# A change to a kernel

A Trainium2 kernel in raw Bass. Each change is traced through the code before it is run; then its result is given, and at the end why.

## The inputs

From the reference program:

~~~python
D_MODEL = 1024
BATCH = 1
SEQ = 512
DEPTH = 2
N_MIXERS = 4
RMS_EPS = 1e-6
LN_EPS = 1e-5
SSD_EXPAND = 2
SSD_D_INNER = SSD_EXPAND * D_MODEL
SSD_HEAD_DIM = 64
SSD_N_HEADS = SSD_D_INNER // SSD_HEAD_DIM
SSD_N_GROUPS = 8
SSD_HEADS_PER_GROUP = SSD_N_HEADS // SSD_N_GROUPS
SSD_D_STATE = 128
SSD_CONV = 4
SSD_CHUNK = 128
SSD_BC_DIM = SSD_N_GROUPS * SSD_D_STATE
SSD_CONV_DIM = SSD_D_INNER + 2 * SSD_BC_DIM
SSD_IN_DIM = SSD_D_INNER + SSD_CONV_DIM + SSD_N_HEADS
CONF_WIDTH = D_MODEL
CONF_KERNEL = 31
LRU_WIDTH = 1280
LRU_BLOCK = 256
LRU_N_BLOCKS = LRU_WIDTH // LRU_BLOCK
LRU_CONV = 4
LRU_C = 8.0
SGU_CHUNK = 128
SGU_FFN = 4 * D_MODEL
SGU_HALF = SGU_FFN // 2
SGU_GROUPS = 8
SGU_GROUP_DIM = SGU_HALF // SGU_GROUPS
FFN_HIDDEN = 2816
FFN_CONV = 3
_first_inputs = first_inputs
_narrow_inputs = first_inputs
DEPTH_2 = 1
MEM_LEN = 256
MLA_HEADS = 8
QK_NOPE = 64
QK_ROPE = 32
V_HEAD = 64
Q_LORA = 256
KV_LORA = 256
ROPE_THETA = 10000.0
Q_BLOCK = 128
S5_GROUP_CH = 16
def setup_inputs(seed=0):
    out = dict(first_inputs(seed))
    for name, value in second_inputs(seed + 1).items():
        if name != "x":
            out[name + "_2"] = value
    return out
def setup_inputs(seed=0):
    import zlib
    import numpy as np
    out = dict(_drawn_inputs(seed))
    spreads = {}
    factors = {}
    for name, (base, spread) in spreads.items():
        noise = np.random.default_rng([zlib.crc32(name.encode()), seed]).standard_normal(out[name].shape)
        drawn = base * np.exp(spread * noise) if base else spread * noise
        out[name] = __import__('jax').numpy.asarray(drawn.astype(out[name].dtype))
    for name, factor in factors.items():
        out[name] = (out[name] * factor).astype(out[name].dtype)
    return out
~~~

## The kernel

This version passes the check below. Parts that the changes do not touch are left out, as marked.

~~~python
from contextlib import ExitStack
import numpy as np
# ... lines 3 to 8 stand in the diff
ACT = mybir.ActivationFunctionType
AX = mybir.AxisListType
P = 128
T = 512
D = 1024
NK = D // P
TC = T // P
NSLOT = 2
NBANK = 4
SLOT = 8 * 512
PAD = 3
D_INNER, HEADS, CONV_DIM = 2048, 32, 4096
FFN, FFN_TILES = 2816, 22
# ... lines 22 to 29 left out
class Count:
    def __init__(self, start=0):
        self.s, self.dyn, self.per, self.s0 = start, 0, 0, 0
    @property
    def v(self):
        return self.s + self.dyn
    def inc(self, k=1):
        self.s += k
    def enter(self, i, per):
        self.s0, self.per, self.dyn = self.s, per, i * per
    def leave(self, n):
        assert self.s - self.s0 == self.per, (self.s - self.s0, self.per)
        self.s, self.dyn = self.s0 + n * self.per, 0
# ... lines 43 to 48 left out
class Params:
    def __init__(self):
        self.rows, self.base, self.n = [], {}, 0
    def add(self, name, ap):
        n = ap.shape[0]
# ... lines 54 to 57 left out
            self.rows.append((self.n // P, self.n % P, k, ap[done:done + k, :]))
            done += k
            self.n += k
# ... lines 61 to 66 stand in the diff
          "c_out_b", "d_in_w", "d_in_b", "d_ln_g", "d_ln_b", "d_sp_w", "d_sp_b", "d_out_w", "d_out_b")
def shape_constants():
    k = np.zeros((P, 68), np.float32)
# ... lines 70 to 76 left out
def build(nc, A, out):
    ctx = ExitStack()
# ... lines 79 to 84 stand in the diff
        par.add("norm_mix", A["norm_mix"].rearrange("l (n p) -> (l n) p", p=P))
        par.add("norm_ffn", A["norm_ffn"].rearrange("l (n p) -> (l n) p", p=P))
# ... lines 87 to 102 left out
        ident = sb("ident", [P, P])
        ones = sb("ones", [P, P])
        tri = sb("tri", [P, P])
        stri = sb("stri", [P, P])
# ... lines 107 to 120 stand in the diff
            if dt == BF16:
                n = (n + 1) // 2
            a = top[0]
            top[0] += n
            assert top[0] <= ARENA, (top[0], ARENA)
            ap = arena[:, a:a + n]
            if dt != F32:
                ap = ap.bitcast(dt)
            if len(shape) == 2:
                ap = ap.rearrange("p (a b) -> p a b", b=shape[1])
# ... lines 131 to 136 stand in the diff
            return col(pcol, par.base[name] + i)
        tp = [ctx.enter_context(nc.psum_tensor(f"tp{i}", [P, T], F32)) for i in range(NBANK)]
        mp = [ctx.enter_context(nc.psum_tensor(f"mp{i}", [P, T], F32)) for i in range(4)]
        w_ready = [sem(f"w_ready{r}") for r in range(NSLOT)]
        tile_done = sem("tile_done")
        tile_evac = sem("tile_evac")
# ... lines 143 to 151 left out
        ln_ready = sem("ln_ready")
        dve_chain = sem("dve_chain")
# ... lines 154 to 159 stand in the diff
        xtok = carve(TC, D)
        top[0] = 0
        acc = [carve(T) for _ in range(NBANK)]
        yT = carve(16, T)
        xg = [carve(2, T) for _ in range(2)]
        bg = [carve(T) for _ in range(2)]
        cg = [carve(T) for _ in range(2)]
# ... lines 167 to 171 left out
        ea = [carve(T) for _ in range(4)]
        sg = [carve(T) for _ in range(4)]
        cts = carve(4, T)
        st = [carve(256) for _ in range(3)]
        acsm = [carve(T) for _ in range(2)]
# ... lines 177 to 181 left out
        dtx = carve(TC * HEADS)
        dtk = carve(TC * HEADS)
# ... lines 184 to 192 stand in the diff
        glu_b = [carve(T) for _ in range(2)]
        cv = carve(NK, T)
        xc = sq
        lnsq = carve(NK, T)
        top[0] = NBANK * T
# ... lines 198 to 207 left out
        second_top = top[0]
# ... lines 209 to 212 left out
        top[0] = second_top
        attnT = carve(4, T)
        qh = [carve(T) for _ in range(2)]
        kh = [carve(T) for _ in range(2)]
        vh = [carve(TC, 64) for _ in range(2)]
        rq = carve(T)
        pb = [carve(T) for _ in range(3)]
        pt = [carve(T) for _ in range(2)]
# ... lines 221 to 225 left out
        wuq = uT[:, 0:3, :].rearrange("p a b -> p (a b)").rearrange("p (k n) -> p k n", n=768)
        wrot = uT[:, 3, :].rearrange("p (k h n) -> p k h n", k=2, n=32)
        wukv = uT[:, 4:8, :].rearrange("p a b -> p (a b)").rearrange("p (k n) -> p k n", n=1024)
        S5T = 16
        top[0] = second_top
# ... lines 231 to 242 left out
        zr = [carve(T) for _ in range(2)]
        zi = [carve(T) for _ in range(2)]
        cbig = sq[:, 0:2, :].rearrange("p a (b c) -> p a b c", c=P)
        ctr = sq[:, 2, :].rearrange("p (a b) -> p a b", b=P)
# ... lines 247 to 253 left out
        top[0] = NBANK * T
# ... lines 255 to 270 left out
        top[0] = 0
# ... lines 272 to 305 left out
        top[0] = 0
# ... lines 307 to 312 left out
        top[0] = 0
# ... lines 314 to 318 left out
        att = [{k: sem(f"{n}_{k}") for k in ("scores", "masked", "exped", "normed", "turned", "evac", "pv", "out")}
# ... lines 320 to 369 left out
        def _(sp):
            tiles = Count()
            state = {"slots": 0, "last": 0}
            def slot(n_tiles, parts):
                r = state["slots"] % NSLOT
                if state["slots"] >= NSLOT:
                    sp.wait_ge(tile_done, tiles.v - state["last"])
                for dst, src in parts(wring[r]):
                    sp.dma_start(dst, src).then_inc(w_ready[r], 16)
# ... lines 379 to 381 left out
            def loop(n, slots_per, tiles_per, body):
                sp.wait_ge(tile_done, tiles.s - state["last"])
# ... lines 384 to 390 left out
            def thirds(w, k, c0, n):
                def parts(ring):
# ... lines 393 to 398 left out
            def two_cols(w, c0, c1, n):
                def parts(ring):
# ... lines 401 to 407 left out
            def group_cols(w, g):
                def parts(ring):
# ... lines 410 to 479 left out
            def quarter(w, k, c0, n):
                def parts(ring):
# ... lines 482 to 486 left out
            def glu_cols(w, c0, c1, n):
                def parts(ring):
# ... lines 489 to 497 left out
            for two in range(2):
                half = slice(64 * two, 64 * two + 64)
                ld = A["s5_log_dt_2"][0].rearrange("(j two) -> two j", two=2)
                sp.dma_start(ldt[half, :], ld[two, :].partition_broadcast(64), allow_slow_non_contiguous=True).then_inc(in3, 16)
                for dst, name in ((bre, "s5_b_re_2"), (bim, "s5_b_im_2")):
                    v = A[name][0].rearrange("(j two) p h -> two p j h", two=2)
                    sp.dma_start(dst[half, :, :], v[two]).then_inc(in3, 16)
# ... lines 505 to 529 left out
            def load_expert(e, b):
# ... lines 531 to 535 left out
                for a, z in ((0, 3), (3, 6), (6, 8)):
                    sp.dma_start(dst[:, a:z, :], gu[:, a:z, :]).then_inc(w_ready[b], 16)
# ... lines 538 to 546 left out
            sp.wait_ge(tile_done, tiles.v)
# ... lines 548 to 573 left out
        def _(pool):
            ph = Count()
            chain = Count()
            def link(ins):
                chain.inc()
                ins.then_inc(pool_chain, 1)
                pool.wait_ge(pool_chain, chain.v)
# ... lines 581 to 607 left out
            for n in range(2 * TC):
                pool.wait_ge(tile_evac, TOK_TILES + 2 * n + 2)
# ... lines 610 to 640 left out
            with pool.Fori(0, NE // 4 - 2) as i:
# ... lines 642 to 648 left out
            with pool.If(crowded > CAP):
                with pool.Fori(0, 3) as bb:
                    with pool.Fori(0, NE) as e:
# ... lines 652 to 660 left out
        def _(pe):
            ph = Count()
# ... lines 663 to 668 stand in the diff
                slots.inc()
                return wring[r]
            def y_square(y):
                pe.wait_ge(sq_ready, nsq.v + 1)
                nc.tensor.matmul(mp[0][:], ones[:], acc[y % NBANK][:], start=y == 0, stop=y == 15).then_inc(ysq_used, 1)
                nsq.inc()
            def tile(mms, lo=0, hi=P, n=T):
                b = tp[tiles.s % NBANK]
                if tiles.s >= NBANK:
                    pe.wait_ge(tile_evac, tiles.v - NBANK + 1)
                for k, (w, x) in enumerate(mms):
                    ins = nc.tensor.matmul(b[lo:hi, 0:n], w, x, start=k == 0, stop=k == len(mms) - 1)
                ins.then_inc(tile_done, 1)
                tiles.inc()
            def turn(srcs):
                b = tp[tiles.s % NBANK]
                if tiles.s >= NBANK:
                    pe.wait_ge(tile_evac, tiles.v - NBANK + 1)
                for k, src in enumerate(srcs):
                    m = src.shape[0]
                    n = src.shape[1]
                    ins = nc.tensor.transpose(b[0:n, k * P:k * P + m], src, ident[0:m, 0:m])
                ins.then_inc(tile_done, 1)
                tiles.inc()
            def proj(k, xs, n_tiles):
                w = slot_wait()
# ... lines 695 to 700 stand in the diff
                    tile([(w[:, kk, m * P:(m + 1) * P], xs[:, kk, :]) for kk in range(NK)])
            def sum_squares(k, src, bank):
                for kk in range(k):
                    pe.wait_ge(sq_ready, nsq.v + 1)
                    ins = nc.tensor.matmul(mp[bank][:, 0:src.shape[2]], ones[:], src[:, kk, :], start=kk == 0, stop=kk == k - 1)
# ... lines 706 to 708 left out
            def sum_plain(k, src, bank):
                for kk in range(k):
                    ins = nc.tensor.matmul(mp[bank][:, 0:src.shape[2]], ones[:], src[:, kk, :], start=kk == 0, stop=kk == k - 1)
# ... lines 712 to 763 left out
            sum_squares(NK, sq, 0)
            phase_end(pe, "pe", ph)
            pe.wait_ge(misc_in, 16 * 5)
            for c in range(TC):
                for k in range(NK):
                    ins = nc.tensor.matmul(mp[0][:, c * HEADS:(c + 1) * HEADS], uT[:, k, c * P:(c + 1) * P], wdt[:, k, :],
# ... lines 770 to 781 left out
            def project_group():
                w = slot_wait()[:, :].rearrange("p (k n) -> p k n", n=512)
                for m in range(4):
                    tile([(w[:, k, m * P:(m + 1) * P], uT[:, k, :]) for k in range(NK)])
            pe.nop().then_inc(core["pe"], GPER["pe"])
            project_group()
            with pe.Fori(0, 3) as i:
                tiles.enter(i, 8)
                slots.enter(i, 2)
                ssd_group(2 * i, 0, project_group)
                ssd_group(2 * i + 1, 1, project_group)
            tiles.leave(3)
            slots.leave(3)
            ssd_group(6, 0, project_group)
# ... lines 796 to 813 stand in the diff
                phase_end(pe, "pe", ph)
# ... lines 815 to 833 stand in the diff
            phase_end(pe, "pe", ph)
            for s in range(4):
                proj_pairs(uT)
            phase_end(pe, "pe", ph)
# ... lines 838 to 844 stand in the diff
            phase_end(pe, "pe", ph)
            proj(NK, hT, 4)
            pe.wait_ge(in2, 16 * 11)
            for half in range(2):
                tile([(wkr[:, k, 32 * half:32 * half + 32], hT[:, k, :]) for k in range(NK)], lo=64, hi=96)
            for s in range(5):
                proj(NK, hT, 4)
            phase_end(pe, "pe", ph)
            sum_squares(2, sq, 0)
            phase_end(pe, "pe", ph)
            sum_squares(2, sq, 0)
            phase_end(pe, "pe", ph)
            def head_proj(h):
                tile([(wuq[:, k, 96 * h:96 * h + 96], hq[:, k, :]) for k in range(2)], hi=96)
                tile([(wrot[:, k, h, :], hq[:, k, :]) for k in range(2)], lo=64, hi=96)
                tile([(wukv[:, k, P * h:P * h + 64], hkv[:, k, :]) for k in range(2)], hi=64)
                b = tp[tiles.s % NBANK]
                pe.wait_ge(tile_evac, tiles.v - NBANK + 1)
# ... lines 863 to 866 left out
                ins.then_inc(tile_done, 1)
# ... lines 868 to 930 left out
            for s in range(2):
                w = slot_wait()[:, :].rearrange("p (k n) -> p k n", n=1024)
# ... lines 933 to 947 left out
            w = slot_wait()[:, :].rearrange("p (k n) -> p k n", n=512)
            for m in range(4):
                tile([(w[:, k, m * P:(m + 1) * P], mT[:, k, :]) for k in range(NK)], n=256)
            w = slot_wait()[:, :].rearrange("p (k n) -> p k n", n=512)
# ... lines 952 to 972 left out
            pe.wait_ge(glu_ready, 2 + 2 * FFN_TILES + 8 + 8 + 2)
# ... lines 974 to 1009 left out
            def m_gu(n, b, w_value):
                pe.wait_ge(w_ready[b], w_value)
# ... lines 1012 to 1033 left out
            def m_step(e, k):
                b = k % 2
                half = (e - b) // 2 if isinstance(e, int) else None
                turn_no = half if half is not None else (loop_i * 2 + 2 + k // 2)
# ... lines 1038 to 1049 left out
            with pe.Fori(0, NE // 4 - 2) as loop_i:
# ... lines 1051 to 1056 left out
            with pe.If(crowded > CAP):
                with pe.Fori(0, 3) as bb:
                    with pe.Fori(0, NE) as e:
# ... lines 1060 to 1070 left out
        def _(act):
            ph = Count()
            tiles = Count()
            nsq, nstat, nstd = Count(), Count(), Count()
            nconv, nsilu, nxc, nln, nglu = Count(), Count(), Count(), Count(), Count()
            chain = Count()
            def link(ins):
                chain.inc()
                ins.then_inc(act_chain, 1)
                act.wait_ge(act_chain, chain.v)
            def take(dst, func=ACT.Copy, bias=None, lo=0, hi=P, n=T, scale=1.0):
                act.wait_ge(tile_done, tiles.v + 1)
                b = tp[tiles.s % NBANK]
                kw = {} if bias is None else {"bias": bias}
                nc.scalar.activation(dst, b[lo:hi, 0:n], func, scale=scale, **kw).then_inc(tile_evac, 1)
                tiles.inc()
            def take_raw(func=ACT.Copy, bias=None):
                act.wait_ge(conv_ready, nconv.v + 1)
# ... lines 1089 to 1094 stand in the diff
                    nsq.inc()
            def root(bank, width, eps, n=T):
                act.wait_ge(stat_ready, nstat.v + 1)
# ... lines 1098 to 1100 left out
            def layer_norm(k, centred, centred_sq, out_, func, bias, n=T):
                nstat.inc()
                for kk in range(k):
                    act.wait_ge(xc_ready, nxc.v + 1)
                    nc.scalar.activation(centred_sq[:, kk, :], centred[:, kk, :], ACT.Square).then_inc(sq_ready, 1)
# ... lines 1106 to 1108 left out
                for kk in range(k):
                    act.wait_ge(ln_ready, nln.v + 1)
                    nc.scalar.activation(out_[:, kk, :], centred[:, kk, :], func, bias=bias(kk))
                    nln.inc()
            def ssd_rows(g, js):
                for j in js:
                    nc.scalar.activation(acsm[j % 2][0:HEADS, :], acsT[0:HEADS, :], ACT.Copy,
                                         scale=col(ident[0:HEADS, :], 4 * g + j)).then_inc(core["act"], 1)
            def ssd_group(g, b, feed):
# ... lines 1118 to 1120 left out
                for ct in range(2):
# ... lines 1122 to 1124 left out
                    nc.scalar.activation(dst, src, ACT.Copy).then_inc(core["act"], 1)
                act.wait_ge(core["pe"], pe0 + 3)
                nc.scalar.activation(btk, mp[2][:].rearrange("p (c n) -> p c n", n=P), ACT.Copy).then_inc(core["act"], 1)
# ... lines 1128 to 1142 left out
            squares(NK, hT, sq)
# ... lines 1144 to 1154 left out
            def take_group(g, b, first=False):
# ... lines 1156 to 1158 left out
                for q in range(5):
                    if q < 4:
                        take_raw()
                    if q >= 1:
                        act.wait_ge(conv_ready, NBANK + nsilu.v + 1)
                        nc.scalar.activation(dst[q - 1], acc[q - 1][:], ACT.Silu).then_inc(silu_ready, 1)
                        nsilu.inc()
# ... lines 1166 to 1168 left out
            with act.Fori(0, 3) as i:
                for c in (tiles, nconv, nsilu):
                    c.enter(i, 8)
                ssd_group(2 * i, 0, lambda: take_group(2 * i + 1, 1))
                ssd_group(2 * i + 1, 1, lambda: take_group(2 * i + 2, 0))
            for c in (tiles, nconv, nsilu):
                c.leave(3)
# ... lines 1176 to 1184 stand in the diff
                    if y >= NBANK:
                        act.wait_ge(ysq_used, y - NBANK + 1)
                    nc.scalar.activation(acc[y % NBANK][:], yT[:, y, :], ACT.Square).then_inc(sq_ready, 1)
                    nsq.inc()
# ... lines 1189 to 1196 stand in the diff
                root(0, D, 0)
                phase_end(act, "act", ph)
                def pair(p):
                    take_raw()
                    take_raw()
                    act.wait_ge(conv_ready, NBANK - 1 + nconv.v)
                    act.wait_ge(glu_ready, nglu.v + 1)
# ... lines 1204 to 1222 stand in the diff
            root(0, D, 0)
            phase_end(act, "act", ph)
            for j in range(NK):
                act.wait_ge(glu_ready, nglu.v + 1)
                take(glu_a[j % 2][:], ACT.Identity, bias=pc("pw1_b", j))
# ... lines 1228 to 1237 stand in the diff
            root(0, D, 0)
            phase_end(act, "act", ph)
            for dst in (hq[:, 0, :], hq[:, 1, :], hkv[:, 0, :], hkv[:, 1, :]):
                take(dst)
            take(kro[64:96, :], lo=64, hi=96)
            take(krr[64:96, :], lo=64, hi=96)
# ... lines 1244 to 1250 left out
            squares(2, hq, sq)
            root(0, 256, 0)
            for n, dst in enumerate((sinT, cosT)):
# ... lines 1254 to 1256 left out
            squares(2, hkv, sq)
            root(0, 256, 0)
            phase_end(act, "act", ph)
            def head_take(h):
# ... lines 1261 to 1263 left out
                take(qh[b][0:96, :], hi=96)
                if h >= 1:
                    act.wait_ge(head_q, h)
                take(rq[64:96, :], lo=64, hi=96)
                take(kh[b][0:64, :], hi=64)
                take(vh[b].rearrange("p a b -> p (a b)"), n=256)
                nc.scalar.activation(kh[b][64:96, :], kro[64:96, :], ACT.Copy).then_inc(sin_ready, 1)
            def attention(s, n_items, blocks, scale, probs, turned, nmx, rsm, after):
                for n in range(n_items + 2):
# ... lines 1273 to 1279 left out
                    if m >= 0:
# ... lines 1281 to 1283 left out
                        nc.scalar.activation(turned[m % 2][:, 0:blocks(m) * P], mp[2][:, 0:blocks(m) * P], ACT.Copy)\
# ... lines 1285 to 1322 left out
            for m in range(NK):
                act.wait_ge(glu_ready, nglu.v + 1)
# ... lines 1325 to 1354 left out
            for j in range(2):
                act.wait_ge(glu_ready, nglu.v + 1)
# ... lines 1357 to 1371 left out
            def m_silu(n, b):
                wait(moe["gu"], n + 1)
                wait(moe["act"], n)
                nc.scalar.activation(silg, tp[b][:, 0:256], ACT.Silu).then_inc(moe["silu"], 1)
            def m_xT(n, b):
                wait(moe["turned"], n + 1)
                wait(moe["gu"], n - 1)
                for half in range(2):
                    ins = nc.scalar.activation(xeT[b][:, 4 * half:4 * half + 4, :],
                                               tp[2 + half][:].rearrange("p (k n) -> p k n", n=P), ACT.Copy)
                ins.then_inc(moe["xT"], 1)
            def m_actT(n):
                wait(moe["actturned"], n + 1)
                wait(moe["down"], n)
                nc.scalar.activation(actET, mp[0][:, 0:256].rearrange("p (k n) -> p k n", n=P), ACT.Copy).then_inc(moe["actT"], 1)
            def m_y0(n, b):
                wait(moe["down"], n + 1)
                wait(moe["scattered"], 16 * n - 16)
                nc.scalar.activation(ye[b][:, 0:512], mp[2][:], ACT.Copy).then_inc(moe["y0"], 1)
# ... lines 1391 to 1400 left out
            with act.Fori(0, NE // 4 - 2) as i:
# ... lines 1402 to 1407 left out
            with act.If(crowded > CAP):
                with act.Fori(0, 3) as bb:
                    with act.Fori(0, NE) as e:
# ... lines 1411 to 1423 left out
        def _(dve):
            ph = Count()
            chain = Count()
            tiles = Count()
            nconv, nsilu, nstat, nstd, nglu = Count(), Count(), Count(), Count(), Count()
            V = nc.vector
            def link(ins):
# ... lines 1431 to 1436 stand in the diff
                link(V.reciprocal(rinv[:, 0:n], std[:, 0:n]))
                for kk in range(k):
                    ins = V.scalar_tensor_tensor(dst[:, kk, :], src[:, kk, :], gain(kk), rinv[:, 0:n], ALU.mult, ALU.mult)
                    if last is not None:
                        ins.then_inc(last, 1)
            def layer_norm(k, src, centred, gain, n=T):
# ... lines 1443 to 1445 left out
                for kk in range(k):
                    V.tensor_tensor(centred[:, kk, :], src[:, kk, :], rinv[:, 0:n], ALU.subtract).then_inc(xc_ready, 1)
                nstat.inc()
                norm_scale(k, centred, centred, gain, last=ln_ready, n=n)
            def convolve(taps, w, bias, dst):
                r = raw[tiles.s % NBANK]
                dve.wait_ge(tile_evac, tiles.v + 1)
# ... lines 1453 to 1458 left out
                nconv.inc()
                ins.then_inc(conv_ready, 1)
            def residual(m, scale=None):
                r = raw[tiles.s % NBANK][:, PAD:PAD + T]
                dve.wait_ge(tile_evac, tiles.v + 1)
                h = at(hT, m)
                if scale is None:
                    ins = V.tensor_tensor(h, h, r, ALU.add)
                else:
                    ins = V.scalar_tensor_tensor(h, h, scale, r, ALU.mult, ALU.add)
                tiles.inc()
                nconv.inc()
                ins.then_inc(conv_ready, 1)
            def conv_group(g):
                for q in range(4):
                    c = 2 * g + q if q < 2 else (16 + g if q == 2 else 24 + g)
                    dve.wait_ge(silu_ready, nsilu.v + 1)
                    convolve(4, lambda t: pc("a_conv_w", 32 * t + c), pc("a_conv_b", c), acc[q][:])
                    nsilu.inc()
            def ssd_group(g, b, feed):
# ... lines 1479 to 1516 left out
                for ct in range(2):
                    dve.wait_ge(core["pe"], pe0 + 12 + ct)
                    V.scalar_tensor_tensor(at(yT, 2 * g + ct), xg[b][:, ct, :], col(dskc, 2 * g + ct), mp[ct][:],
# ... lines 1520 to 1526 left out
            norm_scale(NK, hT, uT, lambda k: pc("norm_mix", k))
# ... lines 1528 to 1549 left out
            V.tensor_tensor(dend, mp[2][:, 0:P], acs, ALU.subtract).then_inc(dend_ready, 1)
# ... lines 1551 to 1555 left out
            with dve.Fori(0, 3) as i:
                tiles.enter(i, 8), nconv.enter(i, 8), nsilu.enter(i, 8)
                chain.enter(i, 24)
                ssd_group(2 * i, 0, lambda: conv_group(2 * i + 1))
                ssd_group(2 * i + 1, 1, lambda: conv_group(2 * i + 2))
            tiles.leave(3), nconv.leave(3), nsilu.leave(3), chain.leave(3)
# ... lines 1562 to 1568 stand in the diff
                tiles.inc()
                nconv.inc()
# ... lines 1571 to 1578 stand in the diff
                norm_scale(NK, hT, uT, lambda k: pc("norm_ffn", layer * NK + k))
                phase_end(dve, "dve", ph)
                def pair(p, b):
                    for half in range(2):
                        c = p + FFN_TILES * half
                        if half == 0:
                            dve.wait_ge(silu_ready, NBANK + nsilu.v - 1)
                        convolve(3, lambda t: pc("f_conv_w", (layer * 3 + t) * 2 * FFN_TILES + c),
                                 pc("f_conv_b", layer * 2 * FFN_TILES + c), acc[(2 * b + half) % NBANK][:])
                    dve.wait_ge(silu_ready, NBANK + nsilu.v + 1)
                    nsilu.inc()
# ... lines 1590 to 1608 stand in the diff
            nstat.inc()
            norm_scale(NK, hT, uT, lambda k: pc("norm_mix", NK + k))
# ... lines 1611 to 1613 left out
            for j0 in range(0, NK, 2):
                pair = (j0, j0 + 1)
                for j in pair:
                    dve.wait_ge(tile_evac, tiles.v + 2)
                    tiles.inc(2)
                    V.tensor_tensor(hg[:, j, CONF_TAPS - 1:], glu_a[j % 2][:], glu_b[j % 2][:], ALU.mult).then_inc(glu_ready, 1)
                    nglu.inc()
                dve.wait_ge(glu_ready, 2 + nglu.v)
                for t in range(CONF_TAPS):
                    for j in pair:
# ... lines 1624 to 1627 left out
                        else:
                            dve.wait_ge(dve_chain, chain.v - 1)
                            ins = V.scalar_tensor_tensor(cv[:, j, :], x, w, cv[:, j, :], ALU.mult, ALU.add)
# ... lines 1631 to 1640 stand in the diff
            norm_scale(NK, hT, hT, lambda k: pc("norm_final", k))
            phase_end(dve, "dve", ph)
            tiles.inc(4 + 2 + 20)
            def reduce_angle(r, a, n, shift):
                link(V.tensor_scalar(n, a, 1.0 / TWO_PI, shift, ALU.mult, ALU.add))
                link(V.tensor_scalar(n, n, ROUND, ROUND, ALU.add, ALU.subtract))
# ... lines 1647 to 1712 left out
            for m in range(NK):
                r = raw[tiles.s % NBANK][:, PAD:PAD + T]
                dve.wait_ge(tile_evac, tiles.v + 1)
# ... lines 1716 to 1747 left out
            for dst, a, b, op in ((bda, bre, bim, ALU.subtract), (bdb, bim, bre, ALU.add)):
                link(V.tensor_tensor(btmp, b, wide(11), ALU.mult))
                link(V.tensor_tensor(y5.rearrange("p (a b) -> p a b", b=32)[:, :, 0:16], a, wide(10), ALU.mult))
                for two in range(2):
                    half = slice(64 * two, 64 * two + 64)
# ... lines 1753 to 1761 left out
            def phases(j):
# ... lines 1763 to 1769 left out
                for n, (dst, shift) in enumerate(dsts):
                    ins = V.tensor_tensor(dst, wtb[n], dst, ALU.subtract).then_inc(s5_ph, 1)
# ... lines 1772 to 1776 left out
            for j in range(S5T):
# ... lines 1778 to 1781 left out
                dve.wait_ge(tile_evac, tiles.v + 2)
# ... lines 1783 to 1809 left out
            for m in range(NK):
                dve.wait_ge(tile_evac, tiles.v + 2)
# ... lines 1812 to 1841 left out
            for j in range(2):
                dve.wait_ge(tile_evac, tiles.v + 2)
# ... lines 1844 to 1851 left out
            for m in range(NK):
                dve.wait_ge(tile_evac, tiles.v + 1)
                r = raw[tiles.s % NBANK][:, PAD:PAD + T]
                V.scalar_tensor_tensor(sq[:, m, :], hT[:, m, :], ALPHA, r, ALU.mult, ALU.add).then_inc(conv_ready, 1)
# ... lines 1856 to 1923 left out
            def m_act(n, b, q):
                wait(moe["silu"], n + 1)
                wait(moe["actturned"], n)
                V.scalar_tensor_tensor(actE, tp[b][:, 256:512], swt[q], silg, ALU.mult, ALU.mult).then_inc(moe["act"], 1)
# ... lines 1928 to 1997 left out
~~~

## The check

Each version is built for the chip and then run in the instruction-level simulator with its race detector on. The run must end, and the outputs must be finite and agree with the reference within bounds. A version can fail by a data race, a semaphore race, a deadlock, NaN or inf, wrong values, a read of memory that it has not written, or a refusal by the build. The simulator fills memory that was never written with NaN and refuses most reads of bytes that still belong to an earlier tile.

## Change 1, to the kernel above

~~~diff
--- before.py
+++ after.py
@@ -3,6 +3,7 @@
 import concourse.bass as bass
 from concourse import mybir
 F32 = mybir.dt.float32
+F32R = mybir.dt.float32r
 BF16 = mybir.dt.bfloat16
 I32 = mybir.dt.int32
 ALU = mybir.AluOpType
@@ -61,6 +62,9 @@
     @property
     def blocks(self):
         return -(-self.n // P)
+def halves(k, n):
+    cut = -(-k // 2) * n
+    return (0, cut), (cut, k * n)
 def rows_of(ap):
     return ap.rearrange("(n p) -> n p", p=P)
 UNUSED = ("c_in_w", "c_in_b", "c_conv_w", "c_conv_b", "c_ga_w", "c_ga_b", "c_gx_w", "c_gx_b", "c_lambda", "c_out_w",
@@ -79,6 +83,10 @@
     with ctx:
         def sb(name, shape, dt=F32):
             return ctx.enter_context(nc.sbuf_tensor(name, shape, dt))
+        def sb2(name, shape):
+            with nc.sbuf_tensor(name + "_r", shape, F32R) as r:
+                pass
+            return sb(name, shape), r
         def sem(name):
             return ctx.enter_context(nc.semaphore(name))
         par = Params()
@@ -107,14 +115,14 @@
         kc = sb("kc", [P, 4])
         pcol = sb("pcol", [P, NPB * P])
         hT = sb("hT", [P, NK, T])
-        uT = sb("uT", [P, NK, T])
-        sq = sb("sq", [P, NK, T])
-        wring = [sb(f"wring{r}", [P, SLOT]) for r in range(NSLOT)]
+        uT, uT_r = sb2("uT", [P, NK, T])
+        sq, sq_r = sb2("sq", [P, NK, T])
+        wring, wlo = zip(*[sb2(f"wring{r}", [P, SLOT]) for r in range(NSLOT)])
         raw = [sb(f"raw{r}", [P, PAD + T]) for r in range(NBANK)]
         std = sb("std", [P, T])
         rinv = sb("rinv", [P, T])
         ARENA = 27900
-        arena = sb("arena", [P, ARENA])
+        arena, arena_r = sb2("arena", [P, ARENA])
         top = [0]
         def carve(*shape, dt=F32, at_=None):
             n = int(np.prod(shape))
@@ -131,6 +139,11 @@
             elif len(shape) == 3:
                 ap = ap.rearrange("p (a b c) -> p a b c", b=shape[1], c=shape[2])
             return ap
+        def carve_r(*shape):
+            a = top[0]
+            ap = carve(*shape)
+            r = arena_r[:, a:top[0]]
+            return ap, r if len(shape) == 1 else r.rearrange("p (a b) -> p a b", b=shape[1])
         def pcols(name, i, n=1):
             return cols(pcol, par.base[name] + i, n)
         def pc(name, i=0):
@@ -154,6 +167,10 @@
         act_chain = sem("act_chain")
         pool_chain = sem("pool_chain")
         conv_ready = sem("conv_ready")
+        whi_ready = sem("whi_ready")
+        wlo_ready = sem("wlo_ready")
+        xhi_ready = sem("xhi_ready")
+        xlo_ready = sem("xlo_ready")
         silu_ready = sem("silu_ready")
         out_sem = sem("out_sem")
         pk = carve(NPB, P)
@@ -184,9 +201,21 @@
         dA = carve(TC * HEADS)
         acs = carve(TC * HEADS)
         dend = carve(TC * HEADS)
+        top[0] = ARENA - NSLOT * SLOT
+        flat = lambda b: b[:].rearrange("p a b -> p (a b)")
+        whi = [carve_r(SLOT) for _ in range(NSLOT)]
+        wdhi = [(flat(uT), flat(uT_r)), (flat(sq), flat(sq_r))]
+        u_lo, u_hi = (uT, uT_r), (sq, sq_r)
+        top[0] = NBANK * T + 16 * T
+        yhi = carve_r(16, T)
+        top[0] = NBANK * T
+        y_lo = carve_r(16, T)
         top[0] = NBANK * T
         ffa = carve(FFN_TILES, T)
         sgate = [carve(T) for _ in range(2)]
+        ffhi = carve_r(FFN_TILES, T)
+        top[0] = NBANK * T
+        ff_lo = carve_r(FFN_TILES, T)
         top[0] = NBANK * T
         hg = carve(NK, T + CONF_TAPS - 1)
         glu_a = [carve(T) for _ in range(2)]
@@ -663,6 +692,7 @@
             tiles = Count()
             slots = Count()
             nsq, nstat = Count(), Count()
+            nw, nx = Count(), Count()
             def slot_wait():
                 r = slots.s % NSLOT
                 pe.wait_ge(w_ready[r], 48 * (slots.s // NSLOT + 1) + 48 // NSLOT * slots.dyn)
@@ -695,6 +725,28 @@
                 w = w[:, 0:k * n_tiles * P].rearrange("p (k n) -> p k n", n=n_tiles * P)
                 for m in range(n_tiles):
                     tile([(w[:, kk, m * P:(m + 1) * P], xs[:, kk, :]) for kk in range(k)])
+            def proj_split(k, xhi, x, hi, order, fresh=False, each=None):
+                r = slots.s % NSLOT
+                slots.inc()
+                n = len(order) * P
+                parts = [b[:, 0:k * n].rearrange("p (k n) -> p k n", n=n) for b in (hi[r][1], wlo[r])]
+                xparts = (xhi[1], x[1])
+                for t, m in enumerate(order):
+                    b = tp[tiles.s % NBANK]
+                    pe.wait_ge(tile_evac, tiles.v - NBANK + 1)
+                    for kk in range(k):
+                        if t == 0 and kk in (0, -(-k // 2)):
+                            pe.wait_ge(wlo_ready, nw.v + 1)
+                            nw.inc()
+                        if t == 0 and fresh:
+                            pe.wait_ge(xlo_ready, nx.s + kk + 1)
+                        for q, (wp, xp) in enumerate(((0, 0), (0, 1), (1, 0))):
+                            ins = nc.tensor.matmul(b[:], parts[wp][:, kk, m * P:(m + 1) * P], xparts[xp][:, kk, :],
+                                                   start=kk == 0 and q == 0, stop=kk == k - 1 and q == 2)
+                    ins.then_inc(tile_done, 1)
+                    tiles.inc()
+                    if each is not None:
+                        each(t)
             def proj_pairs(xs):
                 w = slot_wait()[:, :].rearrange("p (k n) -> p k n", n=512)
                 for m in (0, 2, 1, 3):
@@ -796,18 +848,15 @@
             ssd_group(7, 1, lambda: None)
             phase_end(pe, "pe", ph)
             for s in range(4):
-                w = slot_wait()[:, :].rearrange("p (k n) -> p k n", n=512)
-                for m in range(4):
-                    tile([(w[:, k, m * P:(m + 1) * P], uT[:, k, :]) for k in range(NK)])
-                    y_tile = 4 * s + m - 2
-                    if y_tile >= 0:
-                        y_square(y_tile)
+                proj_split(NK, u_hi, u_lo, whi, range(4), fresh=s == 0, each=lambda m: y_square(4 * s + m - 2) if 4 * s + m >= 2 else None)
+            nx.inc(NK)
             for y_tile in (14, 15):
                 y_square(y_tile)
             phase_end(pe, "pe", ph)
             phase_end(pe, "pe", ph)
             for s in range(4):
-                proj(16, yT, 2)
+                proj_split(16, yhi, y_lo, whi, range(2), fresh=s == 0)
+            nx.inc(16)
             phase_end(pe, "pe", ph)
             def ffn():
                 sum_squares(NK, sq, 0)
@@ -815,19 +864,25 @@
                 with pe.Fori(0, 5) as i:
                     tiles.enter(i, 8)
                     slots.enter(i, 2)
-                    proj_pairs(uT)
-                    proj_pairs(uT)
+                    nw.enter(i, 4)
+                    proj_split(NK, u_hi, u_lo, whi, (0, 2, 1, 3), fresh=True)
+                    proj_split(NK, u_hi, u_lo, whi, (0, 2, 1, 3))
                 tiles.leave(5)
                 slots.leave(5)
-                proj_pairs(uT)
+                nw.leave(5)
+                nx.inc(NK)
+                proj_split(NK, u_hi, u_lo, whi, (0, 2, 1, 3))
                 phase_end(pe, "pe", ph)
                 with pe.Fori(0, 2) as i:
                     tiles.enter(i, 4)
                     slots.enter(i, 4)
-                    for _ in range(4):
-                        proj(FFN_TILES, ffa, 1)
+                    nw.enter(i, 8)
+                    for q in range(4):
+                        proj_split(FFN_TILES, ffhi, ff_lo, wdhi, range(1), fresh=q == 0)
                 tiles.leave(2)
                 slots.leave(2)
+                nw.leave(2)
+                nx.inc(FFN_TILES)
                 phase_end(pe, "pe", ph)
             ffn()
             sum_squares(NK, sq, 0)
@@ -838,7 +893,8 @@
             layer_norm(NK, cv, lnsq)
             phase_end(pe, "pe", ph)
             for s in range(2):
-                proj(NK, uT, 4)
+                proj_split(NK, u_hi, u_lo, whi, range(4), fresh=s == 0)
+            nx.inc(NK)
             phase_end(pe, "pe", ph)
             ffn()
             sum_squares(NK, sq, 0)
@@ -1089,6 +1145,27 @@
                 kw = {} if bias is None else {"bias": bias}
                 take(raw[tiles.s % NBANK][:, PAD:PAD + T], func, **kw)
                 nconv.inc()
+            slots = Count(8)
+            def split_half(r, hi, a, b):
+                nc.scalar.activation(hi[r][1][:, a:b], wring[r][:, a:b], ACT.Copy).then_inc(whi_ready, 1)
+            def slot_in():
+                r = slots.s % NSLOT
+                act.wait_ge(w_ready[r], 48 * (slots.s // NSLOT + 1) + 48 // NSLOT * slots.dyn)
+                slots.inc()
+                return r
+            def split_weight(hi, k, n):
+                r = slot_in()
+                for a, b in halves(k, n):
+                    split_half(r, hi, a, b)
+            def split_x(x, hi, ks):
+                for kk in ks:
+                    nc.scalar.activation(hi[1][:, kk, :], x[0][:, kk, :], ACT.Copy).then_inc(xhi_ready, 1)
+            def split_both(hi, k, n, x, xhi):
+                r = slot_in()
+                half = -(-k // 2)
+                for (a, b), ks in zip(halves(k, n), (range(half), range(half, k))):
+                    split_half(r, hi, a, b)
+                    split_x(x, xhi, ks)
             def squares(k, src, dst):
                 for kk in range(k):
                     nc.scalar.activation(dst[:, kk, :], src[:, kk, :], ACT.Square).then_inc(sq_ready, 1)
@@ -1176,9 +1253,12 @@
             ssd_group(6, 0, lambda: take_group(7, 1))
             ssd_group(7, 1, lambda: None)
             phase_end(act, "act", ph)
+            split_both(whi, NK, 512, u_lo, u_hi)
             for m in range(16 + 1):
                 if m < 16:
                     take_raw(ACT.Silu)
+                if m % 4 == 2:
+                    split_weight(whi, *((NK, 512) if m < 12 else (16, 256)))
                 if m >= 1:
                     y = m - 1
                     act.wait_ge(conv_ready, nconv.v - (1 if m < 16 else 0) + NBANK)
@@ -1189,8 +1269,11 @@
             phase_end(act, "act", ph)
             nc.scalar.activation(std[:], mp[0][:], ACT.Sqrt, scale=1.0 / D_INNER, bias=kc[:, 0:1]).then_inc(std_ready, 1)
             phase_end(act, "act", ph)
+            split_x(y_lo, yhi, range(16))
             for m in range(NK):
                 take_raw()
+                if m % 2 == 0:
+                    split_weight(whi, *((16, 256) if m < 6 else (NK, 512)))
             phase_end(act, "act", ph)
             def ffn():
                 squares(NK, hT, sq)
@@ -1204,19 +1287,22 @@
                     nc.scalar.activation(sgate[p % 2][:], acc[(2 * p) % NBANK][:], ACT.Silu).then_inc(silu_ready, 1)
                     nglu.inc()
                     nsilu.inc()
+                split_x(u_lo, u_hi, range(NK))
                 with act.Fori(0, 5) as i:
-                    tiles.enter(i, 8), nconv.enter(i, 8), nsilu.enter(i, 4), nglu.enter(i, 4)
+                    tiles.enter(i, 8), nconv.enter(i, 8), nsilu.enter(i, 4), nglu.enter(i, 4), slots.enter(i, 2)
                     for p in range(4):
                         pair(p)
-                tiles.leave(5), nconv.leave(5), nsilu.leave(5), nglu.leave(5)
+                        if p % 2 == 0:
+                            split_weight(whi, NK, 512)
+                tiles.leave(5), nconv.leave(5), nsilu.leave(5), nglu.leave(5), slots.leave(5)
                 for p in range(2):
                     pair(p)
                 phase_end(act, "act", ph)
-                with act.Fori(0, 2) as i:
-                    tiles.enter(i, 4), nconv.enter(i, 4)
-                    for m in range(4):
-                        take_raw()
-                tiles.leave(2), nconv.leave(2)
+                split_both(wdhi, FFN_TILES, P, ff_lo, ffhi)
+                for m in range(NK):
+                    if m + 1 < NK:
+                        split_weight(wdhi, FFN_TILES, P)
+                    take_raw()
                 phase_end(act, "act", ph)
             ffn()
             squares(NK, hT, sq)
@@ -1228,10 +1314,15 @@
                 take(glu_b[j % 2][:], ACT.Sigmoid, bias=pc("pw1_b", NK + j))
                 nglu.inc()
             phase_end(act, "act", ph)
+            slots.inc(4)
+            split_weight(whi, NK, 512)
             layer_norm(NK, xc, lnsq, uT, ACT.Silu, lambda kk: pc("ln_b", kk))
             phase_end(act, "act", ph)
+            split_x(u_lo, u_hi, range(NK))
             for m in range(NK):
                 take_raw(ACT.Identity, bias=pc("pw2_b", m))
+                if m % 4 == 1:
+                    split_weight(whi, NK, 512)
             phase_end(act, "act", ph)
             ffn()
             squares(NK, hT, sq)
@@ -1431,6 +1522,29 @@
                 chain.inc()
                 ins.then_inc(dve_chain, 1)
                 dve.wait_ge(dve_chain, chain.v)
+            slots = Count(8)
+            nw, nx = Count(), Count()
+            def split_half(r, hi, a, b):
+                dve.wait_ge(whi_ready, nw.v + 1)
+                V.tensor_tensor(wlo[r][:, a:b], wring[r][:, a:b], hi[r][0][:, a:b], ALU.subtract).then_inc(wlo_ready, 1)
+                nw.inc()
+            def split_weight(hi, k, n):
+                r = slots.s % NSLOT
+                slots.inc()
+                for a, b in halves(k, n):
+                    split_half(r, hi, a, b)
+            def split_x(x, hi, ks):
+                for kk in ks:
+                    dve.wait_ge(xhi_ready, nx.v + 1)
+                    V.tensor_tensor(x[1][:, kk, :], x[0][:, kk, :], hi[0][:, kk, :], ALU.subtract).then_inc(xlo_ready, 1)
+                    nx.inc()
+            def split_both(hi, k, n, x, xhi):
+                r = slots.s % NSLOT
+                slots.inc()
+                half = -(-k // 2)
+                for (a, b), ks in zip(halves(k, n), (range(half), range(half, k))):
+                    split_half(r, hi, a, b)
+                    split_x(x, xhi, ks)
             def norm_scale(k, src, dst, gain, last=None, n=T):
                 dve.wait_ge(std_ready, nstd.v + 1)
                 nstd.inc()
@@ -1562,7 +1676,10 @@
             ssd_group(6, 0, lambda: conv_group(7))
             ssd_group(7, 1, lambda: None)
             phase_end(dve, "dve", ph)
+            split_both(whi, NK, 512, u_lo, u_hi)
             for m in range(16):
+                if m % 4 == 2:
+                    split_weight(whi, *((NK, 512) if m < 12 else (16, 256)))
                 dve.wait_ge(tile_evac, tiles.v + 1)
                 r = raw[tiles.s % NBANK][:, PAD:PAD + T]
                 V.tensor_tensor(yT[:, m, :], yT[:, m, :], r, ALU.mult).then_inc(conv_ready, 1)
@@ -1571,8 +1688,11 @@
             phase_end(dve, "dve", ph)
             norm_scale(16, yT, yT, lambda k: pc("a_norm", k))
             phase_end(dve, "dve", ph)
+            split_x(y_lo, yhi, range(16))
             for m in range(NK):
                 residual(m)
+                if m % 2 == 0:
+                    split_weight(whi, *((16, 256) if m < 6 else (NK, 512)))
             phase_end(dve, "dve", ph)
             def ffn(layer):
                 nstat.inc()
@@ -1590,19 +1710,23 @@
                     nglu.inc()
                     dve.wait_ge(conv_ready, NBANK + nconv.v)
                     V.tensor_tensor(at(ffa, p), sgate[b % 2][:], acc[(2 * b + 1) % NBANK][:], ALU.mult).then_inc(glu_ready, 1)
+                split_x(u_lo, u_hi, range(NK))
                 with dve.Fori(0, 5) as i:
                     tiles.enter(i, 8), nconv.enter(i, 8), nsilu.enter(i, 4), chain.enter(i, 16), nglu.enter(i, 4)
+                    slots.enter(i, 2), nw.enter(i, 4)
                     for p in range(4):
                         pair(4 * i + p, p)
-                tiles.leave(5), nconv.leave(5), nsilu.leave(5), chain.leave(5), nglu.leave(5)
+                        if p % 2 == 0:
+                            split_weight(whi, NK, 512)
+                tiles.leave(5), nconv.leave(5), nsilu.leave(5), chain.leave(5), nglu.leave(5), slots.leave(5), nw.leave(5)
                 for p in range(2):
                     pair(20 + p, p)
                 phase_end(dve, "dve", ph)
-                with dve.Fori(0, 2) as i:
-                    tiles.enter(i, 4), nconv.enter(i, 4)
-                    for m in range(4):
-                        residual(4 * i + m)
-                tiles.leave(2), nconv.leave(2)
+                split_both(wdhi, FFN_TILES, P, ff_lo, ffhi)
+                for m in range(NK):
+                    if m + 1 < NK:
+                        split_weight(wdhi, FFN_TILES, P)
+                    residual(m)
                 phase_end(dve, "dve", ph)
             dve.nop().then_inc(glu_ready, 2)
             ffn(0)
@@ -1631,10 +1755,15 @@
                         ins.then_inc(dve_chain, 1)
                         chain.inc()
             phase_end(dve, "dve", ph)
+            slots.inc(4)
+            split_weight(whi, NK, 512)
             layer_norm(NK, cv, xc, lambda k: pc("ln_g", k))
             phase_end(dve, "dve", ph)
+            split_x(u_lo, u_hi, range(NK))
             for m in range(NK):
                 residual(m)
+                if m % 4 == 1:
+                    split_weight(whi, NK, 512)
             phase_end(dve, "dve", ph)
             ffn(1)
             nstat.inc()
~~~

### Trace

1. The diff in order.
 - F32R name and `halves(k, n)`.
 - `sb2` pairs a released F32R tensor with an F32 tensor of the same shape, for uT, sq, wring and arena.
 - `carve_r` adds F32R arena views.
 - Four semaphores: whi_ready, wlo_ready, xhi_ready, xlo_ready.
 - Arena layout: whi, yhi/y_lo, ffhi/ff_lo; `wdhi` on uT/sq.
 - PE: `proj_split`, three matmuls per kk, in the z, out, FFN up, FFN down and pw2 phases.
 - ACT: copies into hi, prefetching one slot.
 - DVE: in-place subtract into lo. The down loops on ACT and DVE become unrolled Python loops.

2. Views. The `_r` tensor is entered and left before `sb(name, shape)`, so scoped allocation gives the same bytes twice with no growth. `wlo` is therefore wring. `whi` starts at 27900 - 8192 = 19708 and ends at 27900, which meets the assertion exactly. `yhi` starts at 2048 + 8192 = 10240 and ends at 18432. `y_lo` is 2048..10240, the place where `yT` was carved after four acc tiles. `ffa` is 2048..13312, sgate goes to 14336, and ffhi is 14336..25600. `ff_lo` starts at 2048 and equals ffa. Offsets agree.

3. Does ffhi overlap whi (19708..25600)? Yes. whi is read by PE through the up phase. ffhi is written by ACT only after `phase_end(act, "act", ph)`. The down weights use wdhi, so nothing in whi is live there. In the conformer, hg takes 8*542 = 4336, ending at 6384; glu_a/glu_b end at 8432, cv at 12528 and lnsq at 16624. All are below 19708, so slot 39's early split into whi[1] (23804..27900) is not hit.

4. Slot numbers. SSD uses 0..7, hence `Count(8)`.
 - z: `split_both` takes 8; m=2,6,10 take 9,10,11 with (8,512); m=14 takes 12 with (16,256).
 - out: m=0,2,4 take 13,14,15; m=6 takes 16 with (8,512), the first up slot.
 - up: 5*2 takes 17..26; PE consumes 16..25 in its loop and 26 after it.
 - down: 27, then seven more, 28..34.
 - `slots.inc(4)` covers glu slots 35..38; 39 is pw2's first, m=1 takes 40, m=5 takes 41 for the second FFN.
 DVE has the same m conditions, so order and shapes match on all three engines.

5. ACT's load wait: for slot 8, r=0, 48*(4+1)=240, the fifth use of that slot. In the loop s=17 gives 48*9 + 24*2i = 432+48i; trip 4 gives 624, the thirteenth use of r=1, and slot 25 is indeed use 13. `leave(5)` sets 27. The formula holds.

6. Counts of wlo_ready. Each slot has two halves. PE waits at t==0 for kk in (0, 4), (0, 8) or (0, 11), and `halves` cuts at 4*512, 8*256 and 11*128, the start of that kk in the (k n) layout. z raises nw by 8 on PE; DVE is at 10 because slot 12 is ahead. The out phase begins by waiting for 9, which is slot 12's. The loops enter with per 4 on PE (two slots) and DVE (two splits). The down loop has per 8 on PE for four slots; DVE there is unrolled. Sums stay equal.

7. Counts of x. DVE raises xlo 8, 16, 8, 22, 8, 8, 22; PE's `nx.inc` is NK, 16, NK, 22, NK and the FFN again. Inside `pe.Fori(0, 5)` every trip waits for `nx.s + kk + 1`, fixed values met on trip 0 and still met later. Only rising counters are involved, each incremented by one engine.

8. Can a slot be overwritten while in use? ACT writes hi[r] after w_ready[r]. SP raised that after `sp.wait_ge(tile_done, tiles.v - state["last"])`, so the tiles of slot s-2 are complete. The Trainium skill's TensorE page says matmuls complete in program order, so the last matmul's increment covers the earlier reads. DVE's read of old hi precedes PE's through wlo_ready. DVE overwrites wring only after whi_ready, hence after ACT read it. PE lacks a w_ready wait, but the chain DMA, ACT, DVE, PE supplies it. This closes.

9. uT and sq as operands. z: ACT copies uT into sq after a phase end; DVE waits xhi_ready and writes uT in place. uT has no later use in its old value. FFN: PE's sum_squares reads of sq precede the phase end before `split_x`. Conformer: xc is sq; the phase end after layer_norm separates it. Down: slot 27, r=1, goes to sq; slot 28 to uT; 2816 of 4096 columns. The up phase's readers are finished. At m=1 slot 29 rewrites sq, and its w_ready implies slot 27's tile done. A same-engine read of a fresh DVE result is not added: each subtract reads data from ACT, DMA or a prior phase.

10. Does prefetch deadlock? z, m=6: ACT has taken tile 6, then wants slot 10, loaded once slot 8's tiles 0..3 are done. DVE at m=6 splits before its multiply. ACT's take of tile 6 needs the multiply of tile 2, already past on DVE. PE's y_square(5) after tile 7 needs ACT's square of 5, which follows this split and needs DVE's multiply of 5 and PE's y_square(1). Out, m=6: slot 16 needs slot 14, tiles 4 and 5, taken. Down, m=1: split of 29 needs tile 0, taken at m=0. Up: slot s+1 is split after the first pair of slot s, and its load needs slot s-1 only. The last down trip, m=7, skips the split, so it does not ask for slot 35. No cycle appears.

11. Operand rules and values. Both matmul operands are F32R with 512 outputs, in one bank. hi and lo are written through F32R views, so they are written rounded; DVE reads hi as F32 at the same bytes. hi*hi + hi*lo + lo*hi drops only lo*lo. `start` appears once per tile, at kk 0 and q 0, and `stop` at the last. mp[0]'s y_square group sits in another bank. Values should stay near full precision.

12. Left over: SP later loads wuq and others into uT, and second-layer data into the arena, with its ordering in lines left out. The old down phase did not read uT, while now slot 58 does, and whi/ffhi occupy the high arena. The printed `sp.wait_ge(tile_done, tiles.v)` shows the style of a full wait, but its place relative to those loads cannot be decided. No printed line shows a conflict.

13. Weighing: counts, slots, aliases and prefetch all close. The riskiest new access is ACT's write into uT/sq as down-weight hi, closed by the w_ready wait that follows tile_done and by the phase ends. Residual risk is a race with an unseen early load into uT or the arena. The forecast is a pass.

Verdict before the run: it passes the check (chance of passing: 77 in 100).

### Result

The version read memory that it had not written, or went out of bounds.

~~~text
RuntimeError: Attempt to read data for sbuf tensor arena (id: 28) accessed memory that's potentially conflicting with
  - arena_r (line 87, 
~~~

## Trying a fix

The message refuses a read through `arena` (id 28) of bytes that belong to `arena_r`, made at its line 87; the rest is cut. `sb2` lays both tensors on the same bytes. In the z phase ACT's `split_half` writes the weight's high part through `hi[r][1]`, a view of `arena_r`, and those bytes then belong to that tensor. DVE's `split_half` reads them back as `hi[r][0]`, a view of `arena`. Order is not at fault: `whi_ready` is awaited; the added operand `hi[r][0][:, a:b]` names the wrong owner. A repair has to read through the tensor that wrote. DVE's `split_x` has the same slip with `hi[0]`, on `sq`, `yhi` and `ffhi`, and `wdhi` repeats it on `uT` and `sq`. Changing the readers keeps the rounded F32R writes that the matmuls take.

~~~diff
--- before.py
+++ after.py
@@ -1527,5 +1527,5 @@
             def split_half(r, hi, a, b):
                 dve.wait_ge(whi_ready, nw.v + 1)
-                V.tensor_tensor(wlo[r][:, a:b], wring[r][:, a:b], hi[r][0][:, a:b], ALU.subtract).then_inc(wlo_ready, 1)
+                V.tensor_tensor(wlo[r][:, a:b], wring[r][:, a:b], hi[r][1][:, a:b], ALU.subtract).then_inc(wlo_ready, 1)
                 nw.inc()
             def split_weight(hi, k, n):
@@ -1537,5 +1537,5 @@
                 for kk in ks:
                     dve.wait_ge(xhi_ready, nx.v + 1)
-                    V.tensor_tensor(x[1][:, kk, :], x[0][:, kk, :], hi[0][:, kk, :], ALU.subtract).then_inc(xlo_ready, 1)
+                    V.tensor_tensor(x[1][:, kk, :], x[0][:, kk, :], hi[1][:, kk, :], ALU.subtract).then_inc(xlo_ready, 1)
                     nx.inc()
             def split_both(hi, k, n, x, xhi):
~~~

Each high part is now written and read through one tensor. The originals are still read through the F32 tensors that wrote them, and PE reads both parts through the F32R tensors. No count, wait or byte of space changes. The new risk is DVE taking one F32 and one F32R input, which the build might refuse. A race in a left-out line could also have been hidden by the early stop. Both look less likely than a pass. Chance of passing: 76 in 100.

The patched version passed the check.

The passing run confirms that reading each high part through the tensor that wrote it satisfies the check, and that the build takes F32 and F32R inputs together; the patched version was not run on a chip. One run covered both hunks, so neither is proven alone. Address, order and waits stay as they were, and only the tensor name and dtype of DVE's second input differ: the patch only quiets the check and gives up no part of the change.

## Why change 1 failed

The rule comes from the check's text: most reads of bytes that still belong to an earlier tile are refused. Here neither the equal address nor the wait on `whi_ready` lifted that. Before the change each of these buffers had a single name. The bytes are written and DVE waits for ACT's increment, so the code shows only the checker objecting. The Trainium skill's DMA page says that a float32r source is read as float32, which fits but concerns DMA. The chip was not run.

The trace in hindsight. Step 11 went wrong: "DVE reads hi as F32 at the same bytes". It named the failing access and took equal addresses as sufficient. Step 2 had already established that the `_r` tensor is entered and left before `sb(name, shape)`, so two distinct tensors cover each range, but asked only whether the offsets agree. Pairing writer and reader by name would have shown the mismatch. The matmul operands, by contrast, use index 1 (or `wlo`) on both sides, and `wring[r]` is loaded and read under its own name. Step 13's claim that the aliases close is therefore false, and it ranked the wrong access as riskiest. The semaphore counts of steps 6 and 7 hold, and the patched version passed with them unchanged.

To carry over. When a change gives one SBUF range two tensor names for two dtypes, match every read to the name that last wrote those bytes. A view of the writing tensor passes this check where a view of the aliasing tensor does not.
